# A change to a kernel

A Trainium2 kernel in Tile for eight cores. Each change is traced through the code before it is run; then its result is given, and at the end why.

## The inputs

From the reference program:

~~~python
D_MODEL = 1024
BATCH = 1
SEQ = 512
DEPTH = 1
CHUNK = 64
GMLP_BLOCK = 128
GMLP_WIDTH = D_MODEL
GMLP_GROUPS = 8
GMLP_GROUP_DIM = GMLP_WIDTH // GMLP_GROUPS
MLSTM_HEADS = 4
MLSTM_HEAD_DIM = 256
MLSTM_WIDTH = MLSTM_HEADS * MLSTM_HEAD_DIM
CONV_K = 4
FFN_DIM = 4 * D_MODEL
EPS = 1e-6
OFF_U = 0
OFF_V = OFF_U + GMLP_WIDTH
OFF_Q = OFF_V + GMLP_WIDTH
OFF_K = OFF_Q + MLSTM_WIDTH
OFF_MV = OFF_K + MLSTM_WIDTH
OFF_O = OFF_MV + MLSTM_WIDTH
OFF_I = OFF_O + MLSTM_WIDTH
OFF_F = OFF_I + MLSTM_HEADS
OFF_GA = OFF_F + MLSTM_HEADS
OFF_GB = OFF_GA + D_MODEL
IN_COLS = OFF_GB + D_MODEL
kernel_name = "hybrid_gmlp_mlstm_adaln_block"
_first_inputs = setup_float32
_narrow_inputs = setup_float32
~~~

The reference program's inputs, by name, type and shape, before any split over the cores:

~~~text
x: bfloat16 [1, 512, 1024]
c: bfloat16 [1, 1024]
w_ada: bfloat16 [1, 1024, 6144]
b_ada: bfloat16 [1, 6144]
norm1_g: bfloat16 [1, 1024]
w_in: bfloat16 [1, 1024, 8200]
conv_w: bfloat16 [1, 4, 2048]
conv_b: bfloat16 [1, 2048]
mlstm_gate_b: bfloat16 [1, 2, 4]
gmlp_ln_g: bfloat16 [1, 1024]
gmlp_ln_b: bfloat16 [1, 1024]
gmlp_ws: bfloat16 [1, 8, 128, 128]
gmlp_bs: bfloat16 [1, 8, 128]
mlstm_hn_g: bfloat16 [1, 1024]
w_out: bfloat16 [1, 1024, 1024]
norm2_g: bfloat16 [1, 1024]
w_ff1: bfloat16 [1, 1024, 4096]
w_ff2: bfloat16 [1, 4096, 1024]
final_g: bfloat16 [1024]
~~~

## The kernel

This version passes the check below. Lines that stand in the diff are not repeated here, as marked.

~~~python
import math
import numpy as np
import concourse.bass as bass
from concourse import mybir
from concourse.libnrt import (
    TRN2_NUM_CORES_PER_NODE,
    PhysicalAddress,
    get_dma_mask_from_physical,
    logical_to_physical_core_id,
)
AF = mybir.ActivationFunctionType
OP = mybir.AluOpType
AX = mybir.AxisListType
BF = mybir.dt.bfloat16
F32 = mybir.dt.float32
G8 = [list(range(8))]
EPS = 1e-6
NODE = TRN2_NUM_CORES_PER_NODE
def input_shard_spec():
    ax = ("core_a", "core_b", "hbm")
    return {
        "gmlp_ln_g": (None, ax),
        "gmlp_ln_b": (None, ax),
        "mlstm_hn_g": (None, ax),
        "norm2_g": (None, ax),
        "final_g": (ax,),
        "gmlp_ws": (None, ax, None, None),
        "gmlp_bs": (None, ax, None),
        "w_out": (None, None, ax),
        "w_ff1": (None, None, ax),
        "w_ff2": (None, ax, None),
    }
def kernel(tc, ins, outs):
    nc = tc.nc
    ET = mybir.EngineType
    with (
        tc.sbuf_pool(name="sb", bufs=1) as sb,
        tc.psum_pool(name="ps", bufs=6) as psp,
        tc.psum_pool(name="psl", bufs=1) as psl,
        tc.manual_schedule(engines={ET.PE, ET.Activation, ET.DVE, ET.Pool, ET.SP}),
    ):
        emit(tc, nc, sb, psp, psl, ins, outs[0])
def emit(tc, nc, sb, psp, psl, ins, out):
    V_, S_, P_, G_ = nc.vector, nc.scalar, nc.tensor, nc.gpsimd
    def tile(shape, dt, name):
        return sb.tile(shape, dt, name=name)
    def psf():
        return psp.tile([128, 512], F32, name="pf", tag="ps")
    def psb():
        return psp.tile([128, 1024], BF, name="pb", tag="ps")
    def gather(*pairs):
        with tc.collective(replica_groups=G8, shared_outs=[d for d, _ in pairs], sems=1) as cc:
            inc = 0
            for d, s in pairs:
                inc += cc.remote_dma_broadcast_einops(d, s, remote_sem=cc.sems[0], repeat="R p f -> S p R f")
            cc.wait_inc(cc.sems[0], inc, acquire=[d for d, _ in pairs])
    def all_to_all(dst, src):
        with tc.collective(replica_groups=G8, shared_outs=[dst], sems=1) as cc:
            inc = cc.remote_dma_broadcast_einops(dst, src, remote_sem=cc.sems[0], rearrange="R p S f -> S p R f")
            cc.wait_inc(cc.sems[0], inc, acquire=[dst])
    def pair_exchange(other, mine):
        with tc.collective(replica_groups=G8, shared_outs=[other], sems=2) as cc:
            passed = cc.remote_sem_update_broadcast(cc.sems[1]).ins
            for arm in tc.SwitchCoreId([mybir.EngineType.Pool], n=4 * NODE):
                r = arm.logical % 8
                dst = arm.logical - r + (r ^ 1)
                phys = logical_to_physical_core_id(dst % NODE, arm.node_id_4, trn_type="TRN2")
                pa = PhysicalAddress.from_phys(phys)
                mask = get_dma_mask_from_physical(arm.pa.phys, phys)
                cc.remote_dma(other, mine, remote_sem=cc.sems[0], pid=pa.pnc, routing_id=pa.rid, dma_engine_mask=mask)
                n = bin(mask).count("1")
            cc.wait_inc(cc.sems[0], n, acquire=[other])
            cc.wait_inc(cc.sems[1], passed.remote_sem_inc(), acquire=[other])
    def after(inst, prev):
        tc.add_manual_dep(inst.ins, prev.ins.name, mybir.DependencyInfo(mybir.DependencyClass.Sync, mybir.DependencyReason.DATA), reason="pace loads")
    tab = np.zeros((8, 20), np.float32)
    for r in range(8):
        tab[r, r] = 1.0
        tab[r, 8 + r // 2] = 1.0
        tab[r, 12 + (r // 2) * 2] = 0.5
# ... lines 81 to 135 stand in the diff
    V_.memset(zeros[:], 0.0)
    onesf = tile([128, 128], F32, "onesf")
    V_.memset(onesf[:], 1.0)
    onesb = tile([128, 1], BF, "onesb")
    V_.memset(onesb[:], 1.0)
    ln64 = tile([128, 1], F32, "ln64")
    V_.memset(ln64[:], math.log(64.0))
    halo = [tile([128, 515], BF, f"halo{i}") for i in range(2)]
    for i in range(2):
        V_.memset(halo[i][:, 0:3], 0.0)
# ... lines 146 to 151 stand in the diff
    def misc(n):
        a = used[0]
        used[0] += n
        return pw[:, a:a + n]
    def warm(n, w=256):
        for _ in range(n):
            P_.matmul(pw[:, 0:w], zerob[:, 0:128], zerob[:, 0:w], start=True, stop=True)
    pp = psb()
    P_.transpose(pp[:, 0:8], crow[:, :], ident[0:8, 0:8])
    cf = tile([128, 8], F32, "cf")
    ct = tile([128, 8], F32, "ct")
    cact = tile([128, 8], BF, "cact")
    S_.activation(ct[:], pp[:, 0:8], AF.Tanh, scale=0.5)
    V_.tensor_scalar(cf[:], pp[:, 0:8], 0.5, None, op0=OP.mult)
    V_.scalar_tensor_tensor(cact[:], in0=ct[:], scalar=1.0, in1=cf[:], op0=OP.add, op1=OP.mult)
    ssq = tile([128, 4], F32, "ssq")
    rst = tile([128, 4], F32, "rst")
# ... lines 169 to 176 stand in the diff
    mod1 = tile([128, 8, 2], F32, "mod1")
    mod1f = mod1[:].rearrange("p r i -> p (r i)")
    A1 = tile([128, 8], F32, "A1")
    def x_sq(b):
        if b == 1:
            V_.scalar_tensor_tensor(junk2[:], in0=xt[b][:], scalar=1.0, in1=xt[b][:], op0=OP.mult, op1=OP.mult, accum_out=ssq[:, b:b + 1])
        else:
            S_.activation(junk[:], xt[b][:], AF.Square, accum_out=ssq[:, b:b + 1])
        G_.tensor_scalar(rst[:, b:b + 1], ssq[:, b:b + 1], 1.0 / 1024, EPS, op0=OP.mult, op1=OP.add)
        G_.tensor_tensor(rst[:, b:b + 1], rst[:, b:b + 1], nhalf[:, 0:1], op=OP.pow)
    def x_sc(b):
# ... lines 188 to 260 stand in the diff
    with nc.allow_low_precision("one-hot selection, exact in bf16"):
        V_.tensor_reduce(wg2[:], wgt[:], axis=AX.X, op=OP.add)
    gbt = tile([128, 2, 4], F32, "gbt")
# ... lines 264 to 286 stand in the diff
        S_.copy(halo[0][:, t0:t0 + 256], p_[:, 0:256])
        V_.tensor_copy(halo[1][:, t0:t0 + 256], p_[:, 256:512])
    mine = [tile([128, 2, 256], BF, f"mine{c}") for c in range(2)]
    other = [tile([128, 2, 256], BF, f"other{c}") for c in range(2)]
    def conv(c):
        p_ = psf()
        t0 = c * 256
        for i in range(2):
            for j in range(4):
                P_.matmul(p_[:, i * 256:(i + 1) * 256], dg[:, i * 4 + j, :], halo[i][:, t0 + j:t0 + j + 256], start=(j == 0), stop=(j == 3))
        return p_
    def silu(c, p_):
        for i in range(2):
# ... lines 300 to 328 stand in the diff
            pnat[c] = psf()
        t0 = (2 * c + b) * 128
        for k in range(8):
            P_.matmul(pnat[c][:, b * 256:(b + 1) * 256], xn[k][:, t0:t0 + 128], wn[:, k, :], start=(k == 0), stop=(k == 7))
    nat(0, 0)
    pab = psf()
# ... lines 335 to 340 stand in the diff
    E = [tile([128, 512 - 128 * b], BF, f"E{b}") for b in range(4)]
    def dmask(c):
        V_.tensor_tensor(dM[:, 2 * c:2 * c + 2, :], Mb[:, c * 256:(c + 1) * 256].rearrange("p (b t) -> p b t", t=128), maskb[:].unsqueeze(1).to_broadcast([128, 2, 128]), op=OP.add)
    def expo(b, t0, t1, masked=False):
# ... lines 345 to 359 stand in the diff
        P_.matmul(pMc[:, b:b + 1], Mb[:, b * 128:(b + 1) * 128], identf[:, 0:1], start=True, stop=True)
    Mc = tile([128, 4], F32, "Mc")
# ... lines 362 to 372 stand in the diff
        todo = []
        for b in range(2 * c + 2):
            t0 = max(b * 128, c * 256)
            todo.append((b, t0, t1 - t0))
        banks = []
        off = 512
        for b, t0, n in todo:
            if off + n > 512:
                banks.append(psf())
                off = 0
            s = banks[-1][:, off:off + n]
            off += n
            tt = t0 - c * 256
            P_.matmul(s, mine[b // 2][:, 1, (b % 2) * 128:(b % 2 + 1) * 128], mine[c][:, 0, tt:tt + n], start=True, stop=False)
            P_.matmul(s, other[b // 2][:, 1, (b % 2) * 128:(b % 2 + 1) * 128], other[c][:, 0, tt:tt + n], start=False, stop=True)
            e0 = t0 - b * 128
            V_.tensor_tensor(P[b][:, e0:e0 + n], s, E[b][:, e0:e0 + n], op=OP.mult)
    pden = misc(4)
    gvn = tile([128, 4, 128], BF, "gvn")
    st = [tile([128, 4, 2], F32, f"st{c}") for c in range(2)]
    sta = [tile([128, 8, 8], F32, f"sta{c}") for c in range(2)]
    bn = tile([128, 8, 6], F32, "bn")
    sq = tile([128, 2, 4], F32, "sqm")
    Dt = tile([128, 4], F32, "Dt")
    def nums(c):
        for b in range(2):
            tb = 2 * c + b
            for s in range(tb + 1):
                P_.matmul(pnum[:, tb * 128:(tb + 1) * 128], P[s][:, (tb - s) * 128:(tb - s + 1) * 128], V[:, s, :], start=(s == 0), stop=(s == tb))
            for s in range(tb + 1):
                P_.matmul(pden[:, tb:tb + 1], P[s][:, (tb - s) * 128:(tb - s + 1) * 128], onesb[:], start=(s == 0), stop=(s == tb))
    def gelu_nat(c):
        S_.activation(gvn[:, 2 * c:2 * c + 2, :], pnat[c][:].rearrange("p (b n) -> p b n", n=256)[:, :, 0:128], AF.Gelu_apprx_tanh)
    def bnstat(c, src, kind):
        for b in range(2):
            j = c * 4 + kind * 2 + b
            V_.bn_stats(bn[:, j, :], src(2 * c + b))
        for b in range(2):
            j = c * 4 + kind * 2 + b
# ... lines 412 to 424 stand in the diff
        tm = tile([128, 8, 8], F32, f"tm{c}")
        V_.tensor_tensor(tm[:], sta[c][:].rearrange("p r f -> p f r"), selw[:], op=OP.mult)
        V_.tensor_reduce(red[c][:].rearrange("p b f -> p (b f)"), tm[:], axis=AX.X, op=OP.add)
        V_.tensor_tensor(rs[c][:], red[c][:, :, 0], red[c][:, :, 0], op=OP.mult)
        V_.tensor_tensor(rs[c][:], red[c][:, :, 1], rs[c][:], op=OP.subtract)
        V_.tensor_tensor(rs[c][:], rs[c][:], epsD[c][:], op=OP.add)
        G_.tensor_tensor(rs[c][:], rs[c][:], nhalf[:], op=OP.pow)
    acts = {}
    def gate(nm, c):
        t0 = c * 256
        p_ = psf()
        for k in range(8):
            P_.matmul(p_[:, 0:256], wcol[nm][:, k, :], xn[k][:, t0:t0 + 256], start=(k == 0), stop=(k == 7))
        a = tile([128, 256], BF, f"{nm}_a{c}")
        if nm == "u":
            S_.activation(a[:], p_[:, 0:256], AF.Gelu_apprx_tanh)
# ... lines 441 to 454 stand in the diff
    P_.transpose(pp3[:, 128:256], wsn[:], ident[:])
    v2 = tile([128, 4], F32, "v2")
    V_.tensor_copy(v2[:], pp3[:, 0:4])
    wsT = tile([128, 128], BF, "wsT")
    V_.tensor_copy(wsT[:], pp3[:, 128:256])
    V_.memset(wsT[64:128, 0:64], 0.0)
    browf = tile([1, 128], F32, "browf")
    V_.tensor_copy(browf[:], brow[:])
# ... lines 463 to 473 stand in the diff
        u1 = tile([128, 256], BF, f"U1{c}")
        V_.tensor_scalar(u1[:], acts["ga", c][:], 0.5, 0.5, op0=OP.mult, op1=OP.add)
        V_.tensor_tensor(u1[:], u1[:], acts["u", c][:], op=OP.mult)
        gt = tile([128, 256], BF, f"Gt{c}")
        g2 = tile([128, 256], BF, f"G2{c}")
        V_.tensor_scalar(gt[:], acts["gb", c][:], 0.5, 0.5, op0=OP.mult, op1=OP.add)
        V_.tensor_scalar(g2[:], acts["o", c][:], 0.5, 0.5, op0=OP.mult, op1=OP.add)
        V_.scalar_tensor_tensor(gt[:], in0=gt[:], scalar=v2[:, 1:2], in1=g2[:], op0=OP.mult, op1=OP.mult)
        U1[c], Gt[c] = u1, gt
    vn = tile([128, 4, 128], BF, "vn")
    hn = tile([128, 4, 128], BF, "hn")
    T2 = tile([128, 128], F32, "T2")
    mgall = [tile([128, 8, 256], BF, f"ma{c}") for c in range(2)]
    def norms(c):
        for b in range(2):
            tb = 2 * c + b
            V_.tensor_scalar(hn[:, tb, :], pnum[:, tb * 128:(tb + 1) * 128], red[c][:, 2 + b, 0:1], rs[c][:, 2 + b:3 + b], op0=OP.subtract, op1=OP.mult)
        for b in range(2):
            tb = 2 * c + b
            V_.tensor_scalar(vn[:, tb, :], gvn[:, tb, :], red[c][:, b, 0:1], rs[c][:, b:b + 1], op0=OP.subtract, op1=OP.mult)
    def mixtr(c):
        phT = psb()
        pmix = psf()
        for b in range(2):
            P_.transpose(phT[:, b * 128:(b + 1) * 128], hn[:, 2 * c + b, :], ident[:])
        for b in range(2):
            P_.matmul(pmix[:, b * 128:(b + 1) * 128], vn[:, 2 * c + b, :], wsT[:], start=True, stop=True)
        return phT, pmix
    def merge(c, phT, pmix):
        m = tile([128, 256], BF, f"m{c}")
        Y = tile([128, 256], BF, f"Y{c}")
# ... lines 505 to 547 stand in the diff
    A2 = tile([128, 1], F32, "A2")
    sh2 = tile([128, 8], BF, "sh2")
    V_.tensor_tensor(tmo[:], mf, sel[:, 0:8].unsqueeze(1).to_broadcast([128, 4, 8]), op=OP.mult)
# ... lines 551 to 558 stand in the diff
    hsall = [tile([128, 8, 2], F32, f"hsall{c}") for c in range(2)]
    def stage_out(c):
        t0 = c * 256
        po = psf()
        for k in range(8):
            P_.matmul(po[:, 0:256], wout[:, k, :], mgall[c][:, k, :], start=(k == 0), stop=(k == 7))
# ... lines 565 to 571 stand in the diff
        for b in range(2):
            P_.matmul(pst[:, b:b + 1], hq[:, b * 128:(b + 1) * 128], onesb[:], start=True, stop=True)
# ... lines 574 to 579 stand in the diff
            P_.matmul(pt[:, b * 128:(b + 1) * 128], hT[:, (2 * c + b) * 128:(2 * c + b + 1) * 128], identf[:], start=True, stop=True)
        S_.copy(hTt[:, 2 * c:2 * c + 2, :], pt[:, 0:256].rearrange("p (b t) -> p b t", t=128))
    def rstd_cols(src, nb, name):
        r = tile([128, nb], F32, name)
        V_.tensor_reduce(r[:], src, axis=AX.X, op=OP.add)
        V_.tensor_scalar(r[:], r[:], 1.0 / 1024, EPS, op0=OP.mult, op1=OP.add)
        G_.tensor_tensor(r[:], r[:], nhalf[:, 0:nb], op=OP.pow)
        return r
    fts = [None, None]
    def stage_ff1(c):
        pff = []
        for f in range(4):
            if f % 2 == 0:
                bank = psf()
            p_ = bank[:, (f % 2) * 256:(f % 2 + 1) * 256]
            for k in range(8):
                P_.matmul(p_, wff1[:, k, f * 128:(f + 1) * 128], hall[c][:, k, :], start=(k == 0), stop=(k == 7))
            pff.append(p_)
            if f == 0:
                r = rstd_cols(hsall[c][:].rearrange("p r b -> p b r"), 2, f"hr{c}")
            if f == 1:
                prb = psf()
                for b in range(2):
                    P_.matmul(prb[:, b * 128:(b + 1) * 128], r[:, b:b + 1].to_broadcast([128, 128]), identf[:], start=True, stop=True)
                rB = tile([128, 256], F32, f"rB{c}")
                S_.copy(rB[:], prb[:, 0:256])
        ft = []
        for f in range(4):
            t1 = tile([128, 256], F32, f"t1{c}{f}")
            t2 = tile([128, 256], BF, f"ft{c}{f}")
            V_.tensor_tensor(t1[:], pff[f], rB[:], op=OP.mult)
            V_.tensor_scalar(t1[:], t1[:], b1[:, f:f + 1], 0.0, op0=OP.add, op1=OP.max)
            S_.activation(t2[:], t1[:], AF.Square)
            ft.append(t2)
        fts[c] = ft
    def ff2_block(b, dst):
        c, tb = b // 2, (b % 2) * 128
        for nh in range(2):
            p_ = psf()
            for f in range(4):
                P_.matmul(p_[:], fts[c][f][:, tb:tb + 128], wff2[:, f, nh * 512:(nh + 1) * 512], start=(f == 0), stop=(f == 3))
            o = dst[:, nh * 4:(nh + 1) * 4, :]
            if nh == 0:
                S_.copy(o, p_[:].rearrange("p (s n) -> p s n", n=128))
            else:
                V_.tensor_copy(o, p_[:].rearrange("p (s n) -> p s n", n=128))
    oall = {}
    osall = {}
    def stage_red(bs, fa):
        nb = len(bs)
        p_ = psf()
        for k in range(8):
            P_.matmul(p_[:, 0:nb * 128], ident[:], fa[:, k, :], start=(k == 0), stop=(k == 7))
        y = tile([128, nb * 128], BF, f"y{bs[0]}")
        h2 = tile([128, nb, 128], F32, f"h2{bs[0]}")
        s = tile([128, nb], F32, f"os{bs[0]}")
        hj = tile([128, 128], F32, f"hj{bs[0]}")
        V_.tensor_tensor(h2[:], p_[:, 0:nb * 128].rearrange("p (b n) -> p b n", n=128), g2B.unsqueeze(1).to_broadcast([128, nb, 128]), op=OP.mult)
        V_.tensor_tensor(h2[:], h2[:], hTt[:, bs[0]:bs[0] + nb, :], op=OP.add)
        for i in range(nb):
            S_.activation(hj[:], h2[:, i, :], AF.Square, accum_out=s[:, i:i + 1])
        V_.tensor_tensor(y[:].rearrange("p (b n) -> p b n", n=128), h2[:], fgB.unsqueeze(1).to_broadcast([128, nb, 128]), op=OP.mult)
        oa = tile([128, 8, nb * 128], BF, f"oa{bs[0]}")
        osa = tile([128, 8, nb], F32, f"osa{bs[0]}")
        gather((oa[:], y[:]), (osa[:], s[:]))
        return oa, osa
    def stage_fin(bs, oa, osa):
        nb = len(bs)
        r = rstd_cols(osa[:].rearrange("p r b -> p b r"), nb, f"or{bs[0]}")
        for i in range(nb):
# ... lines 650 to 664 stand in the diff
    gf = tile([128, 2, 128], F32, "gf")
# ... lines 666 to 671 stand in the diff
    fs01 = tile([128, 8, 2, 128], BF, "fs01")
    ff2_block(0, fs01[:, :, 0, :])
    ff2_block(1, fs01[:, :, 1, :])
    fa01 = tile([128, 8, 256], BF, "fa01")
    all_to_all(fa01[:], fs01[:].rearrange("p s b n -> p s (b n)"))
    stage_ff1(1)
    o01 = stage_red([0, 1], fa01)
    fs, fa = {}, {}
    for b in (2, 3):
        fs[b] = tile([128, 8, 128], BF, f"fs{b}")
        fa[b] = tile([128, 8, 128], BF, f"fa{b}")
        ff2_block(b, fs[b][:])
        all_to_all(fa[b][:], fs[b][:])
    stage_fin([0, 1], *o01)
    o2 = stage_red([2], fa[2])
    o3 = stage_red([3], fa[3])
    stage_fin([2], *o2)
    stage_fin([3], *o3)
~~~

## The check

Each version is built for the chip and then run in the instruction-level simulator with its race detector on. The run must end, and the outputs must be finite and agree with the reference within bounds. A version can fail by a data race, a semaphore race, a deadlock, NaN or inf, wrong values, a read of memory that it has not written, or a refusal by the build. The simulator fills memory that was never written with NaN and refuses most reads of bytes that still belong to an earlier tile. Tile gives a tile its slot at its first write; tiles of one tag take their slots in the order in which the code first writes them, while other ready work may be reordered; a deadlock over slots is found when the kernel is built. The race detector takes semaphore waits and drains, with what follows from them, as order. Queue order serves between TensorE's matmuls and transposes, except in the row-tile case below; on another engine it does not order a compute instruction's write after an earlier compute instruction's read, whatever the distance. It also counts as data races, when nothing orders them, two engines on one PSUM bank and 32-partition quadrant, reads included; two matmuls from different row tiles of one tiling mode into one bank and quadrant; and two Pool instructions in which different Q7 cores both read or both write the same 16 partitions, the cores being counted from each operand's start partition. A wait on an engine's compute instruction covers its earlier compute instructions. Most reads of SBUF or PSUM bytes last written under another tensor's name are refused, padding included.

## Change 1, to the kernel above

~~~diff
--- before.py
+++ after.py
@@ -81,55 +81,63 @@
         tab[r, 12 + (r // 2) * 2 + 1] = 0.5
     dtab = nc.inline_tensor(tab, name="seltab")
     crow = tile([8, 128], BF, "crow")
-    pk1 = tile([14, 128], BF, "pk1")
+    pk1 = tile([10, 128], BF, "pk1")
+    pk2 = tile([4, 128], BF, "pk2")
+    pk3 = tile([4, 128], BF, "pk3")
+    gb8 = tile([128, 8], BF, "gb8")
+    wsn = tile([128, 128], BF, "wsn")
+    brow = tile([1, 128], BF, "brow")
+    bsrow = tile([1, 128], BF, "bsrow")
     xt = [tile([128, 1024], BF, f"xt{b}") for b in range(4)]
-    dma, adma = nc.sync.dma_start, nc.scalar.dma_start
+    dma, adma, gdma = nc.sync.dma_start, nc.scalar.dma_start, nc.gpsimd.dma_start
     def xload(eng, b):
         eng(out=xt[b][:], in_=ins["x"][0, b * 128:(b + 1) * 128, :])
     xload(dma, 0)
+    xload(adma, 1)
+    gdma(out=crow[:], in_=ins["c"][0].rearrange("(k p) -> k p", p=128))
     xload(dma, 2)
-    adma(out=crow[:], in_=ins["c"][0].rearrange("(k p) -> k p", p=128))
-    xload(adma, 1)
     xload(adma, 3)
-    adma(out=pk1[6:14, :], in_=ins["norm1_g"][0].rearrange("(k p) -> k p", p=128))
     pid = nc.sync.partition_id()
     wada_v = ins["w_ada"][0].rearrange("(k p) n -> p k n", p=128)
     win_v = ins["w_in"][0].rearrange("(k p) n -> p k n", p=128)
     wada1 = tile([128, 8, 256], BF, "wada1")
     dma(out=wada1[:], in_=wada_v[:, :, bass.ds(pid * 256, 256)])
     dma(out=pk1[0:2, :], in_=ins["b_ada"][0, bass.ds(pid * 256, 256)].rearrange("(k p) -> k p", p=128))
-    dma(out=pk1[2:6, :], in_=ins["b_ada"][0, bass.ds(pid * 512 + 2048, 512)].rearrange("(k p) -> k p", p=128))
     sel = tile([128, 20], F32, "sel")
-    dma(out=sel[:], in_=dtab[bass.ds(pid, 1), :].to_broadcast([128, 20]))
     pkc = tile([10, 128], BF, "pkc")
-    dma(out=pkc[0:8, :], in_=ins["conv_w"][0].rearrange("j (a n) -> j a n", a=2)[:, :, bass.ds(pid * 128, 128)])
-    dma(out=pkc[8:10, :], in_=ins["conv_b"][0].rearrange("(a n) -> a n", a=2)[:, bass.ds(pid * 128, 128)])
     wg8 = tile([128, 8, 8], BF, "wg8")
-    dma(out=wg8[:], in_=win_v[:, :, 6144:6152])
-    gb8 = tile([128, 8], BF, "gb8")
-    dma(out=gb8[:], in_=ins["mlstm_gate_b"][:, :, :].rearrange("a b c -> a (b c)").to_broadcast([128, 8]))
     wcol = {}
     def colw(nm, off):
         w = tile([128, 8, 128], BF, f"w_{nm}")
         wcol[nm] = w
         return w[:], win_v[:, :, bass.ds(pid * 128 + off, 128)]
+    dma(out=pkc[0:8, :], in_=ins["conv_w"][0].rearrange("j (a n) -> j a n", a=2)[:, :, bass.ds(pid * 128, 128)])
+    dma(out=pkc[8:10, :], in_=ins["conv_b"][0].rearrange("(a n) -> a n", a=2)[:, bass.ds(pid * 128, 128)])
     o_, i_ = colw("q", 2048)
     dma(out=o_, in_=i_)
+    dma(out=sel[:], in_=dtab[bass.ds(pid, 1), :].to_broadcast([128, 20]))
+    dma(out=wg8[:], in_=win_v[:, :, 6144:6152])
+    wko, wki = colw("k", 3072)
+    dma(out=wko[:, 0:4, :], in_=wki[:, 0:4, :])
     identf = tile([128, 128], F32, "identf")
     G_.memset(identf[:], 1.0)
     G_.affine_select(out=identf[:], in_=identf[:], compare_op=OP.is_equal, fill=0.0, base=0, pattern=[[-1, 128]], channel_multiplier=1)
+    gdma(out=pk1[2:10, :], in_=ins["norm1_g"][0].rearrange("(k p) -> k p", p=128))
+    gdma(out=gb8[:], in_=ins["mlstm_gate_b"][:, :, :].rearrange("a b c -> a (b c)").to_broadcast([128, 8]))
     triu = tile([128, 128], F32, "triu")
     G_.memset(triu[:], 1.0)
     G_.affine_select(out=triu[:], in_=triu[:], compare_op=OP.is_ge, fill=0.0, base=0, pattern=[[1, 128]], channel_multiplier=-1)
     maskb = tile([128, 128], F32, "maskb")
     G_.memset(maskb[:], 0.0)
     G_.affine_select(out=maskb[:], in_=maskb[:], compare_op=OP.is_ge, fill=1e30, base=0, pattern=[[1, 128]], channel_multiplier=-1)
+    nhalf = tile([128, 4], F32, "nhalf")
+    V_.memset(nhalf[:], -0.5)
     zerob = tile([128, 512], BF, "zerob")
     V_.memset(zerob[:], 0.0)
-    nhalf = tile([128, 4], F32, "nhalf")
-    V_.memset(nhalf[:], -0.5)
     dummy = tile([128, 4], F32, "dummy")
-    S_.activation(dummy[:], nhalf[:], AF.Tanh)
+    def preload(func):
+        S_.activation(dummy[:], nhalf[:], func)
+    preload(AF.Tanh)
     ident = tile([128, 128], BF, "ident")
     V_.tensor_copy(ident[:], identf[:])
     zeros = tile([128, 512], F32, "zeros")
@@ -146,6 +154,10 @@
     epsD = [tile([128, 4], F32, f"epsD{c}") for c in range(2)]
     for c in range(2):
         V_.memset(epsD[c][:], EPS)
+    spx = tile([128, 4], F32, "spx")
+    V_.memset(spx[:, 0:1], 0.0)
+    selw = tile([128, 8, 8], F32, "selw")
+    V_.memset(selw[:, 0:4, :], 0.125)
     pw = psl.tile([128, 512], F32, name="pw")
     pnum = psl.tile([128, 512], F32, name="pnum")
     used = [256]
@@ -169,8 +181,9 @@
     junk = tile([128, 1024], BF, "junk")
     junk2 = tile([128, 1024], BF, "junk2")
     xs = [tile([128, 1024], BF, f"xs{b}") for b in range(4)]
-    pxT = [psb() for _ in range(4)]
-    v1 = tile([128, 14], F32, "v1")
+    pxT = [psb() for _ in range(5)]
+    xT = [pxT[j][:, o * 512:(o + 1) * 512] for j, o in ((0, 0), (0, 1), (1, 0), (1, 1), (2, 0), (2, 1), (3, 0), (4, 0))]
+    v1 = tile([128, 10], F32, "v1")
     vC = tile([128, 10], F32, "vC")
     cbh = tile([128, 2], F32, "cbh")
     m1s = tile([128, 2], F32, "m1s")
@@ -188,73 +201,50 @@
         V_.tensor_scalar(xs[b][:], xt[b][:], rst[:, b:b + 1], None, op0=OP.mult)
     def x_tr(b):
         for k in range(8):
-            P_.transpose(pxT[k // 2][:, (k % 2) * 512 + b * 128:(k % 2) * 512 + (b + 1) * 128], xs[b][:, k * 128:(k + 1) * 128], ident[:])
+            P_.transpose(xT[k][:, b * 128:(b + 1) * 128], xs[b][:, k * 128:(k + 1) * 128], ident[:])
     for b in range(4):
         x_sq(b)
+    gdma(out=pk3[0:1, :], in_=ins["gmlp_ln_g"][:, :])
+    gdma(out=pk3[1:2, :], in_=ins["mlstm_hn_g"][:, :])
+    gdma(out=pk3[2:3, :], in_=ins["norm2_g"][:, :])
+    gdma(out=pk3[3:4, :], in_=ins["final_g"][:].unsqueeze(0))
+    pm = misc(2)
+    warm(12)
     x_sc(0)
     x_sc(1)
-    x_sc(2)
-    x_sc(3)
-    warm(14)
     x_tr(0)
     warm(2)
     x_tr(1)
     warm(2)
-    x_tr(2)
-    P_.transpose(pp[:, 16:30], pk1[:, :], ident[0:14, 0:14])
+    P_.transpose(pp[:, 16:26], pk1[:, :], ident[0:10, 0:10])
     P_.transpose(pp[:, 32:42], pkc[:, :], ident[0:10, 0:10])
-    V_.tensor_copy(v1[:], pp[:, 16:30])
-    V_.tensor_copy(vC[:], pp[:, 32:42])
-    pm = misc(2)
+    V_.tensor_copy(v1[:], pp[:, 16:26])
+    x_sc(2)
     for i in range(2):
         for k in range(8):
             P_.matmul(pm[:, i:i + 1], wada1[:, k, i * 128:(i + 1) * 128], cact[:, k:k + 1], start=(k == 0), stop=(k == 7))
     i_m1s = V_.tensor_tensor(m1s[:], pm, v1[:, 0:2], op=OP.add)
     gather((mod1[:], m1s[:]))
+    x_sc(3)
+    x_tr(2)
+    warm(2)
     x_tr(3)
-    warm(4)
+    warm(8)
+    V_.tensor_copy(vC[:], pp[:, 32:42])
     V_.tensor_scalar(cbh[:], vC[:, 8:10], 0.5, None, op0=OP.mult)
     dg = tile([128, 8, 128], BF, "dg")
     for a in range(2):
         for j in range(4):
             G_.tensor_scalar(dg[:, a * 4 + j, :], ident[:], vC[:, j * 2 + a:j * 2 + a + 1], None, op0=OP.mult)
-    loads = [i_m1s]
-    def load(o, i, lag=None):
-        d = dma(out=o, in_=i)
-        if lag is not None:
-            after(d, loads[-lag])
-        loads.append(d)
-        return d
-    load(*colw("k", 3072), 1)
+    after(dma(out=wko[:, 4:8, :], in_=wki[:, 4:8, :]), i_m1s)
     wn = tile([128, 8, 256], BF, "wn")
-    load(wn[:, :, 128:256], win_v[:, :, bass.ds(pid * 128 + 4096, 128)])
-    load(wn[:, :, 0:128], win_v[:, :, bass.ds(pid * 128 + 1024, 128)], 2)
-    pk3 = tile([4, 128], BF, "pk3")
-    dma(out=pk3[0:1, :], in_=ins["gmlp_ln_g"][:, :])
-    dma(out=pk3[1:2, :], in_=ins["mlstm_hn_g"][:, :])
-    dma(out=pk3[2:3, :], in_=ins["norm2_g"][:, :])
-    dma(out=pk3[3:4, :], in_=ins["final_g"][:].unsqueeze(0))
-    wsn = tile([128, 128], BF, "wsn")
-    brow = tile([1, 128], BF, "brow")
-    bsrow = tile([1, 128], BF, "bsrow")
-    dma(out=wsn[:], in_=ins["gmlp_ws"][0, 0])
-    dma(out=brow[:], in_=ins["gmlp_ln_b"][:, :])
-    dma(out=bsrow[:], in_=ins["gmlp_bs"][0])
-    for nm, off in (("u", 0), ("ga", 6152), ("gb", 7176), ("o", 5120)):
-        load(*colw(nm, off), 2)
-    xo = tile([128, 4, 128], BF, "xo")
-    load(xo[:], ins["x"][0].rearrange("(b p) d -> p b d", p=128)[:, :, bass.ds(pid * 128, 128)], 2)
-    wada2 = tile([128, 8, 512], BF, "wada2")
-    for q in range(4):
-        load(wada2[:, 2 * q:2 * q + 2, :], wada_v[:, 2 * q:2 * q + 2, bass.ds(pid * 512 + 2048, 512)], 2)
-    wout = tile([128, 8, 128], BF, "wout")
-    load(wout[:], ins["w_out"][0].rearrange("(k p) n -> p k n", p=128), 2)
-    wff1 = tile([128, 8, 512], BF, "wff1")
-    for q in range(4):
-        load(wff1[:, 2 * q:2 * q + 2, :], ins["w_ff1"][0].rearrange("(k p) n -> p k n", p=128)[:, 2 * q:2 * q + 2, :], 2)
-    wff2 = tile([128, 4, 1024], BF, "wff2")
-    for q in range(4):
-        load(wff2[:, q, :], ins["w_ff2"][0, q * 128:(q + 1) * 128, :], 2)
+    dma(out=wn[:, :, 128:256], in_=win_v[:, :, bass.ds(pid * 128 + 4096, 128)])
+    dma(out=wn[:, :, 0:128], in_=win_v[:, :, bass.ds(pid * 128 + 1024, 128)])
+    gdma(out=wsn[:], in_=ins["gmlp_ws"][0, 0])
+    gdma(out=brow[:], in_=ins["gmlp_ln_b"][:, :])
+    gdma(out=bsrow[:], in_=ins["gmlp_bs"][0])
+    o_, i_ = colw("u", 0)
+    dma(out=o_, in_=i_)
     wgt = tile([128, 16, 4], F32, "wgt")
     wg2 = tile([128, 16], BF, "wg2")
     V_.tensor_tensor(wgt[:], wg8[:].rearrange("p k (g h) -> p (k g) h", h=4), sel[:, 8:12].unsqueeze(1).to_broadcast([128, 16, 4]), op=OP.mult)
@@ -264,23 +254,24 @@
     gb2 = tile([128, 2], F32, "gb2")
     V_.tensor_tensor(gbt[:], gb8[:].rearrange("p (g h) -> p g h", h=4), sel[:, 8:12].unsqueeze(1).to_broadcast([128, 2, 4]), op=OP.mult)
     V_.tensor_reduce(gb2[:], gbt[:], axis=AX.X, op=OP.add)
-    selw = tile([128, 8, 8], F32, "selw")
-    V_.memset(selw[:, 0:4, :], 0.125)
     V_.tensor_copy(selw[:, 4:8, :], sel[:, 12:20].unsqueeze(1).to_broadcast([128, 4, 8]))
-    V_.scalar_tensor_tensor(A1[:], in0=mod1f[:, 8:16], scalar=1.0, in1=v1[:, 6:14], op0=OP.add, op1=OP.mult)
+    V_.scalar_tensor_tensor(A1[:], in0=mod1f[:, 8:16], scalar=1.0, in1=v1[:, 2:10], op0=OP.add, op1=OP.mult)
     xn = [tile([128, 512], BF, f"xn{k}") for k in range(8)]
-    for k in range(8):
-        src = pxT[k // 2][:, (k % 2) * 512:(k % 2 + 1) * 512]
-        if k % 3 != 1:
-            V_.tensor_scalar(xn[k][:], src, A1[:, k:k + 1], mod1f[:, k:k + 1], op0=OP.mult, op1=OP.add)
+    order = [0, 2, 1, 4, 3, 5, 7, 6]
+    for k in order:
+        if k in (2, 3, 7):
+            S_.activation(xn[k][:], xT[k], AF.Identity, bias=mod1f[:, k:k + 1], scale=A1[:, k:k + 1])
         else:
-            S_.activation(xn[k][:], src, AF.Identity, bias=mod1f[:, k:k + 1], scale=A1[:, k:k + 1])
-    def qkproj(c):
+            V_.tensor_scalar(xn[k][:], xT[k], A1[:, k:k + 1], mod1f[:, k:k + 1], op0=OP.mult, op1=OP.add)
+    preload(AF.Softplus)
+    def qkproj(c, fill=0):
         p_ = psf()
         t0 = c * 256
-        for i, nm in enumerate("qk"):
-            for k in range(8):
-                P_.matmul(p_[:, i * 256:(i + 1) * 256], wcol[nm][:, k, :], xn[k][:, t0:t0 + 256], start=(k == 0), stop=(k == 7))
+        for j, k in enumerate(order):
+            for i, nm in enumerate("qk"):
+                P_.matmul(p_[:, i * 256:(i + 1) * 256], wcol[nm][:, k, :], xn[k][:, t0:t0 + 256], start=(j == 0 and i == 0), stop=(j == 7 and i == 1))
+            if j < 7:
+                warm(fill)
         return p_
     def halos(c, p_):
         t0 = 3 + c * 256
@@ -300,29 +291,42 @@
             th = tile([128, 256], F32, f"th{c}{i}")
             S_.activation(th[:], p_[:, i * 256:(i + 1) * 256], AF.Tanh, scale=0.5, bias=cbh[:, i:i + 1])
             V_.tensor_scalar(th[:], th[:], 1.0, None, op0=OP.add)
-            V_.scalar_tensor_tensor(mine[c][:, i, :], in0=p_[:, i * 256:(i + 1) * 256], scalar=vC[:, 8 + i:9 + i], in1=th[:], op0=OP.add, op1=OP.mult)
+            last = V_.scalar_tensor_tensor(mine[c][:, i, :], in0=p_[:, i * 256:(i + 1) * 256], scalar=vC[:, 8 + i:9 + i], in1=th[:], op0=OP.add, op1=OP.mult)
         pair_exchange(other[c][:], mine[c][:])
-    pq0 = qkproj(0)
-    halos(0, pq0)
+        return last
+    pq0 = qkproj(0, 1)
     pg = misc(8)
     for b in range(4):
         for k in range(8):
             P_.matmul(pg[:, b * 2:b * 2 + 2], xn[k][:, b * 128:(b + 1) * 128], wg2[:, 2 * k:2 * k + 2], start=(k == 0), stop=(k == 7))
+    halos(0, pq0)
     gv = tile([128, 4, 2], F32, "gv")
     V_.tensor_tensor(gv[:], pg.rearrange("p (b g) -> p b g", g=2), gb2[:].unsqueeze(1).to_broadcast([128, 4, 2]), op=OP.add)
     sp = tile([128, 4], F32, "sp")
     S_.activation(sp[:], gv[:, :, 1], AF.Softplus, scale=-1.0)
+    preload(AF.Exp)
     pc0 = conv(0)
     pF = misc(4)
-    for j in range(4):
-        P_.matmul(pF[:, j:j + 1], triu[:], sp[:, j:j + 1], start=True, stop=(j == 0))
-        for jp in range(j):
-            P_.matmul(pF[:, j:j + 1], onesf[:], sp[:, jp:jp + 1], start=False, stop=(jp == j - 1))
+    P_.matmul(pF, triu[:], sp[:], start=True, stop=False)
+    V_.tensor_tensor_scan(spx[:, 1:4], sp[:, 0:3], zeros[:, 0:3], 0.0, OP.add, OP.add)
+    P_.matmul(pF, onesf[:], spx[:], start=False, stop=True)
     Fn = tile([128, 4], F32, "Fn")
     ac = tile([128, 4], F32, "ac")
     V_.tensor_copy(Fn[:], pF)
     V_.tensor_tensor(ac[:], gv[:, :, 0], Fn[:], op=OP.add)
-    silu(0, pc0)
+    i_ex0 = silu(0, pc0)
+    def load_after(inst, *pairs):
+        for i, (o, src) in enumerate(pairs):
+            d = dma(out=o, in_=src)
+            if i == 0:
+                after(d, inst)
+    wada2 = tile([128, 8, 512], BF, "wada2")
+    a2 = [(wada2[:, 4 * q:4 * q + 4, :], wada_v[:, 4 * q:4 * q + 4, bass.ds(pid * 512 + 2048, 512)]) for q in range(2)]
+    wout = tile([128, 8, 128], BF, "wout")
+    wff1 = tile([128, 8, 512], BF, "wff1")
+    wff2 = tile([128, 4, 1024], BF, "wff2")
+    xo = tile([128, 4, 128], BF, "xo")
+    load_after(i_ex0, colw("ga", 6152), colw("gb", 7176), colw("o", 5120), a2[0])
     pnat = [None, None]
     def nat(c, b):
         if b == 0:
@@ -335,6 +339,7 @@
     for b in range(4):
         P_.matmul(pab[:, b * 128:(b + 1) * 128], ac[:, b:b + 1].to_broadcast([128, 128]), identf[:], start=True, stop=True)
     nat(0, 1)
+    pq1 = qkproj(1)
     Mb = tile([128, 512], F32, "Mb")
     V_.tensor_tensor_scan(Mb[:], pab[:], zeros[:], 0.0, OP.max, OP.max)
     dM = tile([128, 4, 128], F32, "dM")
@@ -345,15 +350,13 @@
         src = dM[:, b, :] if masked else Mb[:, t0:t1]
         S_.activation(E[b][:, t0 - b * 128:t1 - b * 128], src, AF.Exp, scale=-1.0, bias=ac[:, b:b + 1])
     dmask(0)
-    dmask(1)
-    expo(0, 128, 512)
+    expo(0, 128, 256)
     expo(0, 0, 128, True)
     expo(1, 128, 256, True)
-    pq1 = qkproj(1)
-    halos(1, pq1)
     V = tile([128, 4, 128], BF, "V")
     def vcopy(c):
         V_.tensor_copy(V[:, 2 * c:2 * c + 2, :], pnat[c][:].rearrange("p (b n) -> p b n", n=256)[:, :, 128:256])
+    dmask(1)
     vcopy(0)
     pMc = misc(4)
     for b in range(4):
@@ -362,11 +365,13 @@
     V_.tensor_tensor(Mc[:], pMc, Fn[:], op=OP.subtract)
     sm = tile([128, 4], F32, "sm")
     S_.activation(sm[:], Mc[:], AF.Exp, scale=-1.0, bias=ln64[:, 0:1])
+    expo(0, 256, 512)
     expo(1, 256, 512)
     expo(2, 384, 512)
     expo(2, 256, 384, True)
     expo(3, 384, 512, True)
-    pc1 = conv(1)
+    halos(1, pq1)
+    preload(AF.Gelu_apprx_tanh)
     P = [tile([128, 512 - 128 * b], BF, f"P{b}") for b in range(4)]
     def scores(c):
         t1 = (c + 1) * 256
@@ -412,13 +417,14 @@
             V_.bn_aggr(st[c][:, kind * 2 + b, :], bn[:, j, :])
     def stat_send(c):
         V_.tensor_tensor(sq[:, c, :], st[c][:, :, 0], st[c][:, :, 0], op=OP.mult)
-        V_.tensor_tensor(st[c][:, :, 1], st[c][:, :, 1], sq[:, c, :], op=OP.add)
+        done = V_.tensor_tensor(st[c][:, :, 1], st[c][:, :, 1], sq[:, c, :], op=OP.add)
         gather((sta[c][:], st[c][:].rearrange("p b f -> p (b f)")))
         d = pden[:, 2 * c:2 * c + 2]
         D = Dt[:, 2 * c:2 * c + 2]
         V_.scalar_tensor_tensor(D, in0=d, scalar=-1.0, in1=sm[:, 2 * c:2 * c + 2], op0=OP.mult, op1=OP.max)
         V_.tensor_tensor(D, d, D, op=OP.max)
         V_.scalar_tensor_tensor(epsD[c][:, 2:4], in0=D, scalar=EPS, in1=D, op0=OP.mult, op1=OP.mult)
+        return done
     red = [tile([128, 4, 2], F32, f"red{c}") for c in range(2)]
     rs = [tile([128, 4], F32, f"rs{c}") for c in range(2)]
     def stat_use(c):
@@ -441,14 +447,20 @@
         else:
             S_.activation(a[:], p_[:, 0:256], AF.Tanh, scale=0.5)
         acts[nm, c] = a
+    head_src = lambda tb: pnum[:, tb * 128:(tb + 1) * 128]
+    gelu_src = lambda tb: gvn[:, tb, :]
     scores(0)
+    gelu_nat(0)
+    pc1 = conv(1)
+    nums(0)
+    bnstat(0, gelu_src, 0)
     silu(1, pc1)
-    gelu_nat(0)
     gate("u", 0)
-    nums(0)
-    bnstat(0, lambda tb: pnum[:, tb * 128:(tb + 1) * 128], 1)
-    bnstat(0, lambda tb: gvn[:, tb, :], 0)
-    stat_send(0)
+    bnstat(0, head_src, 1)
+    i_st0 = stat_send(0)
+    load_after(i_st0, a2[1], (wout[:], ins["w_out"][0].rearrange("(k p) n -> p k n", p=128)),
+               (xo[:], ins["x"][0].rearrange("(b p) d -> p b d", p=128)[:, :, bass.ds(pid * 128, 128)]),
+               (pk2[:], ins["b_ada"][0, bass.ds(pid * 512 + 2048, 512)].rearrange("(k p) -> k p", p=128)))
     gate("ga", 0)
     pp3 = psb()
     P_.transpose(pp3[:, 0:4], pk3[:, :], ident[0:4, 0:4])
@@ -463,11 +475,13 @@
     bsrowf = tile([1, 128], F32, "bsrowf")
     V_.tensor_copy(bsrowf[:], bsrow[:])
     gate("gb", 0)
-    gate("o", 0)
     pr = psf()
     P_.matmul(pr[0:1, 0:128], onesb[:], wsT[:], start=True, stop=True)
     rrow = tile([1, 128], F32, "rrow")
     V_.tensor_copy(rrow[:], pr[0:1, 0:128])
+    gate("o", 0)
+    P_.matmul(pr[:, 128:256], browf[:], rrow[:], start=True, stop=False)
+    P_.matmul(pr[:, 128:256], onesf[0:1, :], bsrowf[:], start=False, stop=True)
     U1 = [None, None]
     Gt = [None, None]
     def premerge(c):
@@ -505,43 +519,44 @@
         V_.tensor_tensor(m[:], phT[:, 0:256], Gt[c][:], op=OP.mult)
         V_.scalar_tensor_tensor(Y[:].rearrange("p (b t) -> p b t", t=128), in0=pmix[:, 0:256].rearrange("p (b t) -> p b t", t=128), scalar=v2[:, 0:1], in1=T2[:].unsqueeze(1).to_broadcast([128, 2, 128]), op0=OP.mult, op1=OP.add)
         V_.tensor_tensor(Y[:], Y[:], U1[c][:], op=OP.mult)
-        V_.tensor_tensor(m[:], m[:], Y[:], op=OP.add)
+        done = V_.tensor_tensor(m[:], m[:], Y[:], op=OP.add)
         gather((mgall[c][:], m[:]))
+        return done
+    stat_use(0)
+    V_.tensor_copy(T2[:], pr[:, 128:256])
     premerge(0)
-    stat_use(0)
     nat(1, 0)
-    P_.matmul(pr[:, 128:256], browf[:], rrow[:], start=True, stop=False)
-    P_.matmul(pr[:, 128:256], onesf[0:1, :], bsrowf[:], start=False, stop=True)
-    V_.tensor_copy(T2[:], pr[:, 128:256])
+    nat(1, 1)
     norms(0)
-    nat(1, 1)
+    h0 = mixtr(0)
     gelu_nat(1)
-    vcopy(1)
+    S_.copy(V[:, 2:4, :], pnat[1][:].rearrange("p (b n) -> p b n", n=256)[:, :, 128:256])
+    i_m0 = merge(0, *h0)
+    load_after(i_m0, *[(wff1[:, 4 * q:4 * q + 4, :], ins["w_ff1"][0].rearrange("(k p) n -> p k n", p=128)[:, 4 * q:4 * q + 4, :]) for q in range(2)])
     scores(1)
-    h0 = mixtr(0)
-    merge(0, *h0)
-    gate("u", 1)
-    nums(1)
-    bnstat(1, lambda tb: gvn[:, tb, :], 0)
-    bnstat(1, lambda tb: pnum[:, tb * 128:(tb + 1) * 128], 1)
-    stat_send(1)
-    gate("ga", 1)
     pm2 = misc(4)
+    pb2 = psb()
+    P_.transpose(pb2[:, 0:4], pk2[:, :], ident[0:4, 0:4])
     for i in range(4):
         for k in range(8):
             P_.matmul(pm2[:, i:i + 1], wada2[:, k, i * 128:(i + 1) * 128], cact[:, k:k + 1], start=(k == 0), stop=(k == 7))
+    v12 = tile([128, 4], F32, "v12")
+    V_.tensor_copy(v12[:], pb2[:, 0:4])
     m2s = tile([128, 4], F32, "m2s")
-    V_.tensor_tensor(m2s[:], pm2, v1[:, 2:6], op=OP.add)
+    V_.tensor_tensor(m2s[:], pm2, v12[:], op=OP.add)
     mod2 = tile([128, 8, 4], F32, "mod2")
     gather((mod2[:], m2s[:]))
-    gate("gb", 1)
-    gate("o", 1)
+    nums(1)
+    bnstat(1, gelu_src, 0)
+    bnstat(1, head_src, 1)
+    stat_send(1)
+    gate("u", 1)
+    gate("ga", 1)
     pxo = psb()
     for b in range(4):
         P_.transpose(pxo[:, b * 128:(b + 1) * 128], xo[:, b, :], ident[:])
     xoT = tile([128, 512], F32, "xoT")
     S_.copy(xoT[:], pxo[:, 0:512])
-    premerge(1)
     mf = mod2[:].rearrange("p r i -> p (r i)").rearrange("p (a r) -> p a r", r=8)
     tmo = tile([128, 4, 8], F32, "tmo")
     own = tile([128, 4], F32, "own")
@@ -551,8 +566,6 @@
     V_.tensor_reduce(own[:], tmo[:], axis=AX.X, op=OP.add)
     V_.scalar_tensor_tensor(A2[:], in0=own[:, 2:3], scalar=1.0, in1=v2[:, 2:3], op0=OP.add, op1=OP.mult)
     V_.tensor_copy(sh2[:], mf[:, 1, :])
-    stat_use(1)
-    norms(1)
     hT = tile([128, 512], F32, "hT")
     hTt = tile([128, 4, 128], F32, "hTt")
     hall = [tile([128, 8, 256], BF, f"hall{c}") for c in range(2)]
@@ -565,7 +578,7 @@
         h = hT[:, t0:t0 + 256]
         V_.scalar_tensor_tensor(h, in0=po[:, 0:256], scalar=own[:, 0:1], in1=xoT[:, t0:t0 + 256], op0=OP.mult, op1=OP.add)
         hA = tile([128, 256], BF, f"hA{c}")
-        V_.tensor_scalar(hA[:], h, A2[:, 0:1], None, op0=OP.mult)
+        done = V_.tensor_scalar(hA[:], h, A2[:, 0:1], None, op0=OP.mult)
         hq = tile([128, 256], BF, f"hq{c}")
         S_.activation(hq[:], h, AF.Square)
         pst = misc(2)
@@ -574,6 +587,7 @@
         s = tile([128, 2], F32, f"hs{c}")
         V_.tensor_copy(s[:], pst)
         gather((hall[c][:], hA[:]), (hsall[c][:], s[:]))
+        return done
     def residual(c):
         pt = psf()
         for b in range(2):
@@ -650,15 +664,21 @@
             ot = tile([128, 8, 128], BF, f"ot{bs[i]}")
             V_.tensor_scalar(ot[:], oa[:, :, i * 128:(i + 1) * 128], r[:, i:i + 1], None, op0=OP.mult)
             dma(out=out[0, bs[i] * 128:(bs[i] + 1) * 128, :], in_=ot[:].rearrange("p r n -> p (r n)"))
+    i_hA0 = stage_out(0)
+    load_after(i_hA0, *[(wff2[:, 2 * q:2 * q + 2, :], ins["w_ff2"][0, q * 256:(q + 1) * 256, :].rearrange("(a p) n -> p a n", p=128)) for q in range(2)])
+    stat_use(1)
+    gate("gb", 1)
+    gate("o", 1)
+    premerge(1)
+    norms(1)
     pb1 = misc(4)
     for f in range(4):
         for k in range(8):
             P_.matmul(pb1[:, f:f + 1], wff1[:, k, f * 128:(f + 1) * 128], sh2[:, k:k + 1], start=(k == 0), stop=(k == 7))
     b1 = tile([128, 4], F32, "b1")
-    V_.tensor_copy(b1[:], pb1)
     h1 = mixtr(1)
     merge(1, *h1)
-    stage_out(0)
+    V_.tensor_copy(b1[:], pb1)
     pgf = psf()
     P_.matmul(pgf[:, 0:128], own[:, 3:4].to_broadcast([128, 128]), identf[:], start=True, stop=True)
     P_.matmul(pgf[:, 128:256], v2[:, 3:4].to_broadcast([128, 128]), identf[:], start=True, stop=True)
@@ -666,6 +686,7 @@
     S_.copy(gf[:].rearrange("p a n -> p (a n)"), pgf[:, 0:256])
     g2B, fgB = gf[:, 0, :], gf[:, 1, :]
     residual(0)
+    warm(8)
     stage_ff1(0)
     stage_out(1)
     residual(1)
~~~

### Trace

1. The diff, hunk by hunk.
 - Loads: `pk1` shrinks to 10 rows, and `pk2`, `pk3`, `gb8`, `wsn`, `brow`, `bsrow` move up. Some loads go to the Pool queue, and `wko` is split into two halves.
 - `preload`, `spx` and an early `selw` memset are added.
 - `pxT` grows to 5 banks, mapped by `xT`; `v1` has 10 columns.
 - x scaling and transposes are reordered. The paced `load` list goes and `load_after` comes.
 - `order`, the split of `xn` between engines, and an interleaved `qkproj` with `warm`.
 - `pF` becomes two matmuls; `silu`, `stat_send`, `merge` and `stage_out` return an instruction.
 - `expo`, `halos(1)`, `conv(1)`, `nums`, `bnstat`, the gates and `nat` are reordered. `pb2`/`v12` replace `v1[:, 2:6]`. `stage_out(0)` moves before chunk 1's norms.
 - wff2 comes in two pieces, and a `warm(8)` is added.

2. Packed vectors. `pk1[0:2]` takes b_ada and `pk1[2:10]` takes the 8 rows of norm1_g, so 10 rows are all written. The transpose fills `pp[:, 16:26]`, ten 2-byte columns, an even count. `v1[:, 0:2]` feeds `m1s`, and `v1[:, 2:10]` feeds `A1`: 8 values against `mod1f[:, 8:16]`. `pk2` has 4 rows from `pid*512+2048`, transposed to `pb2[:, 0:4]` and copied to `v12`. `m2s` adds `pm2` (PSUM) and `v12` (SBUF), so only one input is in PSUM. The indices agree.

3. PSUM slots of tag "ps", 6 of them. `pp` is first written early, then `pxT[0..4]` in the order of `k` inside `x_tr(0)`: six live. Does the seventh, `pq0`, find a slot? Its first matmul stands after `V_.tensor_copy(vC[:], pp[:, 32:42])`, the last read of `pp`, and after every `xn` read. Later live counts in code order: `pnat[0]`, `pab`, `pq1` make 3; `scores(0)` needs 256+128=384 columns, one bank, beside `pnat[0]`. `gelu_nat(0)` then frees `pnat[0]` before `pc1`. `pr` lives through `gate("o", 0)` until the `T2` copy. Then `pnat[1]`, `phT`, `pmix` make 3. `scores(1)` takes 256+256 and 256+128, two banks. `stage_ff1` holds two banks and `prb`. Every releasing read comes earlier in code than the write that needs its slot, so no slot cycle appears.

4. Interleaved groups in `qkproj`. Does k's half lose its start? Trip j=0, i=0 has `start=True`: the whole bank's bits clear on all four quadrants, and columns 0..255 get bits set. Trip j=0, i=1 has start false and finds columns 256..511 clear, so it overwrites. At j=1 and at j=7 both halves accumulate. The Trainium skill's PSUM page names exactly this idiom, first flag only on the first matmul in the bank with disjoint columns. No other start enters this bank: `warm(fill)` writes `pw`. Each `order` entry 0,2,1,4,3,5,7,6 appears once.

5. The `pw` bank. `warm` uses `start=True` there and clears the bits of misc columns. Is a group open in `pw` at that time? `pm` runs its 8+8 matmuls with no warm inside. `pg` follows `qkproj(0, 1)`. The new `pF` pair is start on `triu`, then `onesf` with start false; the only line between is a Vector scan, so TensorE has nothing between them. `pden`, `pm2`, `pst`, `pb1` each run whole groups. `warm(8)` after `residual(0)` follows all of `pb1`. Clearing bits leaves data for later reads, and the PE-against-Vector accesses are in one tile, which Tile orders by bank.

6. Value of `pF`. The scan with add, add and zeros gives spx[1]=sp0, spx[2]=sp0+sp1, spx[3]=sp0+sp1+sp2; column 0 is memset to 0. Multiplying by ones gives each block the totals of earlier blocks, as the removed `jp` loop did. All four columns of `spx` are written before the matmul.

7. Engine sharing of `pxT`. ScalarE takes k=2,3,7, in `pxT[1]` (both halves) and `pxT[4]`. VectorE takes 0,1 in bank 0, 4,5 in bank 2, 6 in bank 3. No transposed bank is read by two engines.

8. Attention reorder. `E[0]` is filled 128..256 and 0..128, and `E[1]` 128..256, before `scores(0)`, which reads `E[0][0:256]` and `E[1][0:128]`. The remainder, `expo(0, 256, 512)` and the rest, comes before `scores(1)`. `dmask(1)` precedes the masked blocks 2 and 3. `halos(1)` writes columns 259..514 while `conv(0)` reads up to 258, and `conv(1)` follows it. `V[:, 2:4]` is now written by a ScalarE copy from `pnat[1]`, legal, before `nums(1)`.

9. Removed waits and loads. Could SP block on an instruction that needs a later SP load? `wko[:, 4:8]` waits for `i_m1s`, which needs `wada1`, `pk1` and crow, all issued before. ga, gb, o and a2[0] wait for `i_ex0`, which needs q, k, conv weights, already queued. a2[1], wout, xo and pk2 wait for `i_st0`, which needs wn and scores, not those loads. wff1 waits for `i_m0`, which needs the chunk 0 gates and pk3, wsn, brow and bsrow from Pool. wff2 waits for `i_hA0`, which needs wout, xo, wada2, pk2 through mod2. All point backwards. Each wait covers the whole batch by queue position; the readers' own waits come from Tile's tracking.

10. Late stages. `own`, `A2`, `sh2`, `xoT`, `hT` are written before `stage_out(0)`; `fgB` and `hTt` before `stage_red`. wff2's "(a p) n -> p a n" sends row q*256+a*128+p to slot 2q+a, as before. `norms(1)` follows `stat_use(1)` and `nums(1)`; `mixtr(1)` follows. `b1` is copied before `stage_ff1(0)`.

11. Collectives. Their order changes (mod2 before sta1, hall0 before mgall1) equally on every core, and each receives into its own tile with its own block. Pool's sources are all produced by earlier code: `m2s`, `hA`, `s`. Nothing Pool computes later is needed by an earlier send.

12. Preloads. `dummy` is only written, by ScalarE, from `nhalf`, whose memset precedes the first use; Softplus, Exp and Gelu of -0.5 are finite. New SBUF (`pk2`, `spx`, `v12`) is under 1 KiB.

13. Weighing. No step leaves a fault. The riskiest new access is k's start-less first matmul in `qkproj`; `start=(j == 0 and i == 0)` clears the whole bank just before it, which closes it. The forecast is a run that ends with correct values.

Verdict before the run: it passes the check (chance of passing: 87 in 100).

### Result

The version passed the check.

## Why change 1 passed

A near version produced NaN or inf:

~~~text
concourse.bass_interp.WorkerFailure: Worker process crashed during simulation: 1 (exit code 1), 2 (exit code 1), 3 (exit code 1), 4 (exit code 1), 5 (exit code 1), 6 (exit code 1), 7 (exit code 1), 8 (exit code 1)
Worker 1 raised bass_rust.NonfiniteError: pb_180 has 512 nan elements, 28.57142857142857%
(The other workers' errors are in this exception's `raised`, and on stderr.)
~~~

From that version to this one (the hunks that bear on the fault; 3 others are left out):

~~~diff
--- before.py
+++ after.py
@@ -82,5 +82,6 @@
     dtab = nc.inline_tensor(tab, name="seltab")
     crow = tile([8, 128], BF, "crow")
-    pk1 = tile([14, 128], BF, "pk1")
+    pk1 = tile([10, 128], BF, "pk1")
+    pk2 = tile([4, 128], BF, "pk2")
     pk3 = tile([4, 128], BF, "pk3")
     gb8 = tile([128, 8], BF, "gb8")
@@ -122,5 +123,5 @@
     G_.memset(identf[:], 1.0)
     G_.affine_select(out=identf[:], in_=identf[:], compare_op=OP.is_equal, fill=0.0, base=0, pattern=[[-1, 128]], channel_multiplier=1)
-    gdma(out=pk1[6:14, :], in_=ins["norm1_g"][0].rearrange("(k p) -> k p", p=128))
+    gdma(out=pk1[2:10, :], in_=ins["norm1_g"][0].rearrange("(k p) -> k p", p=128))
     gdma(out=gb8[:], in_=ins["mlstm_gate_b"][:, :, :].rearrange("a b c -> a (b c)").to_broadcast([128, 8]))
     triu = tile([128, 128], F32, "triu")
@@ -216,7 +217,7 @@
     x_tr(1)
     warm(2)
-    P_.transpose(pp[:, 16:30], pk1[:, :], ident[0:14, 0:14])
+    P_.transpose(pp[:, 16:26], pk1[:, :], ident[0:10, 0:10])
     P_.transpose(pp[:, 32:42], pkc[:, :], ident[0:10, 0:10])
-    V_.tensor_copy(v1[:], pp[:, 16:30])
+    V_.tensor_copy(v1[:], pp[:, 16:26])
     x_sc(2)
     for i in range(2):
@@ -269,5 +270,5 @@
         for j, k in enumerate(order):
             for i, nm in enumerate("qk"):
-                P_.matmul(p_[:, i * 256:(i + 1) * 256], wcol[nm][:, k, :], xn[k][:, t0:t0 + 256], start=(j == 0), stop=(j == 7))
+                P_.matmul(p_[:, i * 256:(i + 1) * 256], wcol[nm][:, k, :], xn[k][:, t0:t0 + 256], start=(j == 0 and i == 0), stop=(j == 7 and i == 1))
             if j < 7:
                 warm(fill)
@@ -460,5 +461,5 @@
     load_after(i_st0, a2[1], (wout[:], ins["w_out"][0].rearrange("(k p) n -> p k n", p=128)),
                (xo[:], ins["x"][0].rearrange("(b p) d -> p b d", p=128)[:, :, bass.ds(pid * 128, 128)]),
-               (pk1[2:6, :], ins["b_ada"][0, bass.ds(pid * 512 + 2048, 512)].rearrange("(k p) -> k p", p=128)))
+               (pk2[:], ins["b_ada"][0, bass.ds(pid * 512 + 2048, 512)].rearrange("(k p) -> k p", p=128)))
     gate("ga", 0)
     pp3 = psb()
~~~

The place most easily broken is the shared vector tile. In this version `pk1` has 10 rows: `pk1[0:2]` from b_ada and `pk1[2:10]` from norm1_g. Every row is therefore loaded before `P_.transpose(pp[:, 16:26], pk1[:, :], ident[0:10, 0:10])`. The late b_ada slice has its own `pk2[:]`.

The near version kept 14 rows and transposed all of them early, but its load of `pk1[2:6, :]` stood after `i_st0 = stat_send(0)`. Four rows were unwritten at the early transpose. The message fits exactly: 14 columns by 128 partitions are 1792 elements, 4 by 128 are 512, and 512/1792 is 28.57%. The message names no instruction, but `pb` is the name that `psb()` gives its tiles, `pp` among them. The only read of 14 columns of such a tile is the copy into `v1`, so the four unwritten rows are the fault. The deciding rule is the check's: memory never written holds NaN.

A second differing line was not reached by that run: `start=(j == 0)` for both halves of one bank. By the Trainium skill's PSUM page, the second start clears the first half's bits. The q half's next matmul then overwrites, losing the k = 0 term (not run). `start=(j == 0 and i == 0)` prevents it: the k half finds clear bits and overwrites.

On a chip. No chip run of this version is shown, and a pass in the simulator leaves that open.

The trace in hindsight. Steps 2 and 4 decided it: step 2 accounts for all ten `pk1` rows before the transpose, and step 4 follows the single start through both halves of the bank. Step 10 has a slip that does not change the outcome: `hT` is not written before `stage_out(0)` but inside it, through `h = hT[:, t0:t0 + 256]`, and is read there only afterwards. Step 1 also lists `pk2` among the tiles that move up, although it is new. The recounts agree: six live slots in step 3, 384 columns for `scores(0)`, columns 259 to 514 against 258 in step 8, and 288 bytes per partition for the three tiles in step 12. The pass settles, for the simulator, the slot order of step 3 and the backward load waits of step 9.

To carry over. When part of a packed tile's load is moved later, check that every earlier whole-tile read covers only rows already loaded. When two accumulation groups in one bank and 32-partition quadrant are interleaved, check that only the first matmul issued there carries the start.
